# A change to a kernel

A Trainium2 kernel in raw Bass. Each change is traced through the code before it is run; then its result is given, and at the end why.

## The inputs

From the reference program:

~~~python
D_MODEL = 2048
BATCH = 1
SEQ = 1024
DEPTH = 1
DEC_BATCH = 8
DEC_SEQ = 16
PAST_LEN = 1024
CHUNK = 64
WINDOW = 128
WIN_CHUNKS = WINDOW // CHUNK
ATT_WIDTH = D_MODEL // 2
GLA_WIDTH = D_MODEL - ATT_WIDTH
HEAD_DIM = 64
N_HEADS = ATT_WIDTH // HEAD_DIM
N_KV = 4
GQA_REP = N_HEADS // N_KV
N_GLA = 4
GLA_DV = GLA_WIDTH // N_GLA
GLA_DK = GLA_DV // 2
GLA_KW = N_GLA * GLA_DK
GATE_RANK = 16
GATE_TAU = 16.0
EPS = 1e-6
ATT_SCALE = HEAD_DIM ** -0.5
ATT_CACHE = min(WINDOW, PAST_LEN)
IN_SIZES = (ATT_WIDTH, N_KV * HEAD_DIM, N_KV * HEAD_DIM, ATT_WIDTH,
            GLA_KW, GLA_KW, GLA_WIDTH, GLA_WIDTH, GATE_RANK)
IN_TOTAL = sum(IN_SIZES)
SPLITS = tuple(int(s) for s in np.cumsum(IN_SIZES)[:-1])
kernel_name = "hymba_swa_sink_gla_streaming_step"
_drawn_inputs = setup_inputs
def setup_inputs(seed: int = 0) -> dict:
    key = jax.random.key(seed)
    ks = jax.random.split(key, 16)
    f32 = jnp.float32
    nrm = jax.random.normal
    return {
        "x_prompt": nrm(ks[0], (BATCH, SEQ, D_MODEL), f32),
        "x_sample": nrm(ks[1], (DEC_BATCH, DEC_SEQ, D_MODEL), f32),
        "cache_k": nrm(ks[2], (DEPTH, DEC_BATCH, ATT_CACHE, N_KV, HEAD_DIM), f32),
        "cache_v": nrm(ks[3], (DEPTH, DEC_BATCH, ATT_CACHE, N_KV, HEAD_DIM), f32),
        "state_gla": nrm(ks[4], (DEPTH, DEC_BATCH, N_GLA, GLA_DK, GLA_DV), f32) * 0.5,
        "norm_g": 1.0 + 0.02 * nrm(ks[5], (DEPTH, D_MODEL), f32),
        "w_in": nrm(ks[6], (DEPTH, D_MODEL, IN_TOTAL), f32) * D_MODEL ** -0.5,
        "w_gate_up": nrm(ks[7], (DEPTH, GATE_RANK, GLA_KW), f32) * GATE_RANK ** -0.5,
        "b_gate": 0.1 * nrm(ks[8], (DEPTH, GLA_KW), f32),
        "q_norm_g": 1.0 + 0.02 * nrm(ks[9], (DEPTH, HEAD_DIM), f32),
        "k_norm_g": 1.0 + 0.02 * nrm(ks[10], (DEPTH, HEAD_DIM), f32),
        "sinks": 0.5 * nrm(ks[11], (DEPTH, N_HEADS), f32),
        "gla_norm_g": 1.0 + 0.02 * nrm(ks[12], (DEPTH, GLA_DV), f32),
        "w_out": nrm(ks[13], (DEPTH, ATT_WIDTH + GLA_WIDTH, D_MODEL), f32) * (ATT_WIDTH + GLA_WIDTH) ** -0.5,
    }
def setup_inputs(seed=0):
    import zlib
    import numpy as np
    out = dict(_drawn_inputs(seed))
    spreads = {}
    factors = {'q_norm_g': 64.0, 'sinks': 64.0, 'gla_norm_g': 23.926}
    for name, (base, spread) in spreads.items():
        noise = np.random.default_rng([zlib.crc32(name.encode()), seed]).standard_normal(out[name].shape)
        drawn = base * np.exp(spread * noise) if base else spread * noise
        out[name] = __import__('jax').numpy.asarray(drawn.astype(out[name].dtype))
    for name, factor in factors.items():
        out[name] = (out[name] * factor).astype(out[name].dtype)
    return out
~~~

## The kernel

This version passes the check below. Parts that the changes do not touch are left out, as marked.

~~~python
from contextlib import ExitStack
import concourse.bass as bass
from concourse import mybir
P = 128
D_MODEL = 2048
SEQ = 1024
DEC_BATCH = 8
DEC_SEQ = 16
CACHE = 128
HEAD_DIM = 64
N_HEADS = 16
N_KV = 4
GQA = N_HEADS // N_KV
N_GLA = 4
# ... lines 15 to 17 left out
TAU = 16.0
# ... lines 19 to 22 left out
NTP = SEQ // P
# ... lines 24 to 42 left out
LEVELS = (64, 32, 16, 8, 4, 2, 1)
DEC_LEVELS = (8, 4, 2, 1)
# ... lines 45 to 54 left out
M_DIAG = len(LEVELS) * 256
M_SCAN = M_DIAG + 4 * P
M_SCAN_DEC = M_SCAN + 4 * P
M_ALL = M_SCAN_DEC + 4 * P
MASKED = -1.0e30
def project(nc, sem, dram):
    (x_p, x_s, cache_k, cache_v, state, norm_g, w_in, w_up, b_gate, qg, kg, sinks, gla_g, consts, tables,
     win_kp, win_vp, gla_p, win_ks, win_vs, gla_s, h_t, o_t, w_out, y_p, y_s) = dram
    with ExitStack() as ctx:
# ... lines 64 to 71 left out
        work = sb("work", [P, 9216])
        sq_parts = sb("sq_parts", [P, 2 * TN + P], F32R)
        consts_sb = sb("consts_sb", [P, C_MASK0])
        tables_sb = sb("tables_sb", [P, M_ALL], U8)
        w_up_sb = sb("w_up_sb", [LRR + 1, N_GLA * DK])
# ... lines 77 to 97 left out
        banks = [ctx.enter_context(nc.psum_tensor(f"p1_{i}", [P, 512], F32)) for i in range(8)]
# ... lines 99 to 101 left out
        ub = banks[3:8]
# ... lines 103 to 169 left out
        sb_pt = sem("sb_pt")
        sb_s = sem("sb_s")
        sb_w = sem("sb_w")
        sb_xc = sem("sb_xc")
        sb_xt = sem("sb_xt")
        sd_ds = sem("sd_ds")
        sd_gp = sem("sd_gp")
        sd_in = [sem(f"sd_in{i}") for i in range(2)]
        sd_k = sem("sd_k")
        sd_out = [sem(f"sd_out{i}") for i in range(2)]
        sd_q = sem("sd_q")
        sd_up = sem("sd_up")
        sl_a = sem("sl_a")
        sl_b = sem("sl_b")
# ... lines 184 to 190 stand in the diff
        sl_gt = sem("sl_gt")
        sl_ini = sem("sl_ini")
        sl_k = sem("sl_k")
        sl_kt = sem("sl_kt")
        sl_ktok = sem("sl_ktok")
        sl_la = sem("sl_la")
        sl_log = sem("sl_log")
        sl_lr = sem("sl_lr")
        sl_o = sem("sl_o")
        sl_og = sem("sl_og")
        sl_on = sem("sl_on")
        sl_p = sem("sl_p")
        sl_q = sem("sl_q")
        sl_rs = sem("sl_rs")
# ... lines 205 to 210 left out
        sl_vtr = sem("sl_vtr")
        sl_zz = sem("sl_zz")
# ... lines 213 to 247 left out
        def w_raw(j, k, n):
            buf = first_raw if type(j) is int and j == 0 else raw
# ... lines 250 to 253 left out
        def _(sp):
# ... lines 255 to 265 left out
            for half in range(2):
                rows = slice(half * HEAD_DIM, half * HEAD_DIM + HEAD_DIM)
# ... lines 268 to 277 left out
            for half in range(2):
                for gp in range(2):
                    for r in range(GQA):
                        rows = slice(half * HEAD_DIM + r * DEC_SEQ, half * HEAD_DIM + r * DEC_SEQ + DEC_SEQ)
# ... lines 282 to 284 left out
            def load_w(j, col, n):
                for q in range(4):
                    if type(j) is int and j == 1:
# ... lines 288 to 291 left out
            def out_loads():
# ... lines 293 to 304 left out
                def load_pieces(first, last):
                    for p, (q, n, i) in list(enumerate(pieces()))[first:last]:
# ... lines 307 to 316 left out
                for half in range(2):
                    sp.wait_ge(sd_out[half], 16 * N_GLA)
# ... lines 319 to 332 left out
                for g in range(NGRP):
                    for k in range(4 if g == 0 else 0, KT):
# ... lines 335 to 341 left out
                        if piece_after(g, k) is not None:
# ... lines 343 to 347 left out
            def store_item(j, row, n_rows, gates=None):
                for n in range(NG):
# ... lines 350 to 352 left out
                    if gates is None:
# ... lines 354 to 419 left out
        bank_s, bank_t, bank_o = ub[0:2], ub[2:4], ub[4]
        def attend_pe(pe, t, later=0):
            def values():
                pe.wait_ge(sa_v, 16 * t + 16)
                for kt in range(2):
                    for c in range(2):
                        mm = pe.transpose(bank_t[0][:, kt * 256 + c * P:kt * 256 + c * P + P],
                                          a_v[:, c, kt * P:kt * P + P], ident)
                mm.then_inc(sa_vtr, 1)
            def scores(g):
# ... lines 430 to 432 left out
                for half in range(2):
                    rows = slice(half * HEAD_DIM, half * HEAD_DIM + HEAD_DIM)
# ... lines 435 to 438 left out
            def turn(g):
# ... lines 440 to 446 left out
            def outputs(pair):
                pe.wait_ge(sa_pt, 8 * t + (4 * pair + 5))
                pe.wait_ge(sa_out, 2 * t + (pair + 1))
                for kt in range(2):
                    for half in range(2):
                        g = 2 * pair + half
# ... lines 453 to 456 left out
            def at(*stages):
                return lambda: [f(*a) for f, *a in stages]
            stages = {1: at((values,), (scores, 0)), 7: at((scores, 1)), 15: at((turn, 0)), 17: at((scores, 2)),
                      19: at((turn, 1)), 24: at((outputs, 0)), 26: at((scores, 3)), 28: at((turn, 2)),
                      41: at((turn, 3)), 46: at((outputs, 1))}
            return {step + later * (46 - step) // 45: stage for step, stage in stages.items()}
        class attend_act:
            def __init__(self, act):
                self.act = act
            def load(self, t):
                act = self.act
                if type(t) is int and t == 1:
# ... lines 469 to 487 left out
            def exps(self, t, g):
# ... lines 489 to 491 left out
                act.activation(a_es[i], a_sk[i], ACT.Exp).then_inc(sa_e, 1)
                for r in range(GQA):
                    act.activation(a_p[i][:, r, :], a_p[i][:, r, :], ACT.Exp, bias=a_neg[i][:, r:r + 1],
                                   accum_out=a_sum[i][:, r:r + 1]).then_inc(sa_e, 1)
            def copy_probs(self, t, g):
                act = self.act
                if not (type(t) is int and 2 * t + g // 2 == 0):
                    act.wait_ge(sa_o, 2 * t + g // 2)
                for kt in range(2):
                    act.wait_ge(sa_t, 8 * t + (2 * g + kt + 1))
                    act.activation(a_pt[g % 2][:, kt, :], bank_t[kt][:, :], ACT.Copy).then_inc(sa_pt, 1)
            def copy_out(self, t, pair):
                act = self.act
                act.wait_ge(sa_o, 2 * t + (pair + 1))
                act.wait_ge(sa_st, 64 * t + 32 * pair + 16)
                act.activation(a_o, bank_o[:, :], ACT.Copy).then_inc(sa_out, 1)
                act.wait_ge(sa_out, 2 * t + (pair + 2))
                for half in range(2):
                    row = (2 * pair + half) * 256
# ... lines 511 to 513 left out
            def tile(self, t):
                def part_0():
                    self.act.wait_ge(sa_vtr, t + 1)
                    self.act.activation(a_vtok, bank_t[0][:, :].rearrange("p (k n) -> p k n", k=2), ACT.Copy)\
# ... lines 518 to 522 left out
                def part_1():
# ... lines 524 to 527 left out
                    if not (type(t) is int and t == NTP - 1):
# ... lines 529 to 533 left out
        class attend_dve:
# ... lines 535 to 540 left out
            def shift(self, t, g):
# ... lines 542 to 544 left out
                if not (type(t) is int and 4 * t + g < 2):
                    dve.wait_ge(sa_t, 8 * t + (2 * g - 2))
                for r in (0, 2, 1, 3):
                    h = GQA * g + r
                    if r < 2:
                        dve.wait_ge(sa_s, 8 * t + (2 * g + r + 1))
                        dve.nop(nofuse=True)
                    dve.tensor_tensor_reduce(
                        out=a_p[i][:, r, :], in0=bank_s[r % 2][:, (r // 2) * 256:(r // 2) * 256 + 256],
                        in1=a_mask[:, 0, :], scale=1.0, scalar=sink_row[:, h:h + 1], op0=ALU.add, op1=ALU.max,
                        accum_out=a_mx[i][:, r:r + 1]).then_inc(sa_max, 1)
                dve.wait_ge(sa_max, 16 * t + (4 * g + 5))
                dve.tensor_scalar(a_neg[i], a_mx[i], -1.0, None, ALU.mult).then_inc(sa_dv, 1)
                dve.wait_ge(sa_dv, 4 * t + (g + 1))
                dve.tensor_tensor(a_sk[i], sink_row[:, GQA * g:GQA * g + GQA], a_neg[i], ALU.add).then_inc(sa_neg, 1)
            def divide(self, t, g):
# ... lines 561 to 567 left out
                for r in range(GQA):
                    dve.tensor_scalar(a_p[i][:, r, :], a_p[i][:, r, :], a_den[i][:, r:r + 1], None, ALU.mult)\
# ... lines 570 to 581 left out
                    self.dve.tensor_copy(a_mask[:, 0, :], a_mask[:, 1, :]).then_inc(sa_mk, 1)
                    self.divide(t, 3)
                return part_0, part_1, part_2
        def four(x):
            return x.rearrange("p (h n) -> p h n", h=N_GLA)
        l_q, l_k = work[:, 0:512], work[:, 512:1024]
        l_v = work[:, 1024:2048]
        l_vtok = work[:, 2048:3072]
        l_b = work[:, 3072:3584]
        l_e = [work[:, 3584:4096], work[:, 4096:4608]]
        l_z = [work[:, 4608:5120], work[:, 5120:5632]]
        l_att = work[:, 5632:6144]
        l_qe = work[:, 6144:6656]
        l_ktok = work[:, 6656:7168]
# ... lines 596 to 606 stand in the diff
                pe.wait_ge(sl_lr, 16 * t + 16)
                pe.wait_ge(sl_up, 4 * t + 1)
                for h in range(N_GLA):
                    mm = pe.matmul(ub[0][:, h * P:h * P + P], w_up_sb[:, h * P:h * P + P], lr[:, :],
                                   start=True, stop=True)
                mm.then_inc(sl_log, 1)
            def values():
                pe.wait_ge(sl_v, 16 * t + 16)
                pe.wait_ge(sl_on, 4 * t + 1)
                for c in range(8):
# ... lines 617 to 636 stand in the diff
                if i == 1:
# ... lines 638 to 643 stand in the diff
                                   start=True, stop=True)
                mm.then_inc(sl_p, 1)
            def outputs():
                pe.wait_ge(sl_cp, len(LEVELS) * t + len(levels))
                pe.wait_ge(sl_dcp, t + 1)
                pe.wait_ge(sl_vtok, 2 * t + 2)
                for h in range(N_GLA):
                    hs = slice(h * P, h * P + P)
                    out = ub[1 + h // 2][:, (h % 2) * DV:(h % 2) * DV + DV]
                    pe.matmul(out, l_att[:, hs], l_vtok[:, h * DV:h * DV + DV], start=True, stop=False)
                    mm = pe.matmul(out, l_qe[:, hs], l_s[:, h * DV:h * DV + DV], start=False, stop=True)
                    if h % 2:
                        mm.then_inc(sl_o, 1)
                pe.wait_ge(sl_ktok, t + 1)
                for h in range(N_GLA):
                    hs = slice(h * P, h * P + P)
                    mm = pe.matmul(ub[4 * (h // 2)][:, (h % 2) * DV:(h % 2) * DV + DV], l_ktok[:, hs],
                                   l_vtok[:, h * DV:h * DV + DV], start=True, stop=True)
                    if h % 2:
                        mm.then_inc(sl_ds, 1)
            def turn(decoded=False):
                if not decoded:
                    pe.wait_ge(sl_up, 4 * t + 5)
                for c in range(8):
                    if c % 2 == 0:
                        pe.wait_ge(sl_on, 4 * t + (c // 2 + 2))
# ... lines 670 to 679 stand in the diff
                stages[step] = lambda i=i: level(i)
            return stages
        class linear_act:
            def __init__(self, act):
                self.act = act
            def load_lr(self, t):
                self.act.dma_start(lr[0:LRR, :], h_t[LR0:LR0 + LRR, ds(t * P + PAD, P)]).then_inc(sl_lr, 16)
            def load(self, t):
                act = self.act
                cols = ds(t * P + PAD, P)
                act.dma_start(four(l_q), h_t[GQ0:GK0, cols].rearrange("(c p) n -> p c n", p=P)).then_inc(sl_q, 16)
                act.dma_start(four(l_k), h_t[GK0:GV0, cols].rearrange("(c p) n -> p c n", p=P)).then_inc(sl_k, 16)
            def load_v(self, t):
                act = self.act
                if type(t) is int and t == 0:
# ... lines 695 to 697 left out
                act.dma_start(l_v.rearrange("p (c n) -> p c n", c=8),
# ... lines 699 to 707 left out
                act.sem_inc(sl_og, 1)
            def exp(self, t, i, out, in_, scale):
                self.act.activation(out, in_, ACT.Exp, scale=scale / TAU).then_inc(sl_ex, 1)
            def gates(self, t):
                act = self.act
                act.preload_act_table_set("natural_log_exp_and_others")
                act.wait_ge(sl_log, t + 1)
                act.activation(l_e[0], ub[0][:, :], ACT.Abs).then_inc(sl_a, 1)
                act.wait_ge(sl_a, 3 * t + 1)
                act.activation(l_e[0], l_e[0], ACT.Exp, scale=-1.0).then_inc(sl_a, 1)
                act.wait_ge(sl_a, 3 * t + 2)
                act.activation(l_e[0], l_e[0], ACT.Ln, bias=1.0).then_inc(sl_a, 1)
            def values(self, t):
                act = self.act
# ... lines 722 to 727 stand in the diff
                self.exp(t, 0, l_e[0], l_b, 1.0)
                n = DEC_SEQ if dec else P
                act.activation(l_eb[:, 0:4 * P // n], l_b.rearrange("p (m n) -> p m n", n=n)[:, :, n - 1],
                               ACT.Exp, scale=1.0 / TAU).then_inc(sl_eb, 1)
                act.wait_ge(sl_d, (NZ - 1) * t + 1)
                self.exp(t, 1, l_e[1], l_e[1], -1.0)
            def keys(self, t):
                self.act.wait_ge(sl_kt, t + 1)
                self.act.activation(l_ktok, ub[3][:, :], ACT.Copy).then_inc(sl_ktok, 1)
# ... lines 737 to 743 stand in the diff
                for h in range(N_GLA):
                    act.wait_ge(sl_o, 2 * t + (h // 2 + 1))
                    act.activation(l_o[:, h * DV:h * DV + DV], ub[1 + h // 2][:, (h % 2) * DV:(h % 2) * DV + DV],
                                   ACT.Square, accum_out=l_ss[:, h:h + 1]).then_inc(sl_sq, 1)
            def leave(self, t):
                act = self.act
                act.wait_ge(sl_st, 16 * t + 16)
                og = l_og.rearrange("p (h e n) -> p h e n", e=2, n=P)
                for i in range(2):
                    act.wait_ge(sl_gt, 2 * t + (i + 1))
                    bank = ub[3 + i][:, :].rearrange("p (h e n) -> p h e n", e=2, n=P)
                    for e in range(2):
                        act.activation(og[:, 2 * i:2 * i + 2, e, :], bank[:, :, e, :], ACT.Copy,
                                       scale=gn_col[:, e:e + 1]).then_inc(sl_og, 1)
                act.wait_ge(sl_og, 4 * t + 5)
                act.dma_start(o_t[D_MODEL // 2:D_MODEL, ds(t * P, P)].rearrange("(c p) n -> p c n", p=P),
                              l_og.rearrange("p (c n) -> p c n", c=8)).then_inc(sl_st, 16)
            def tile(self, t):
                def part_0():
                    self.gates(t)
                    self.load_lr(t + 1)
                    if not (type(t) is int and t == 0):
                        self.leave(t - 1)
                    self.load_v(t)
                    self.decays(t)
                    self.level(t, 0, LEVELS[0])
                    self.keys(t)
                    for i in range(1, 4):
                        self.level(t, i, LEVELS[i])
                def part_1():
                    self.values(t)
                    for i in range(4, 7):
                        self.level(t, i, LEVELS[i])
                def part_2():
                    self.act.wait_ge(sl_zz, NZ * t + NZ)
                    self.load(t + 1)
                    self.squares(t)
                return part_0, part_1, part_2
        class linear_dve:
            def __init__(self, dve):
                self.dve = dve
            def first(self):
                dve = self.dve
                dve.wait_ge(sb_w, 16 * 5)
                dve.memset(l_s, 0.0).then_inc(sl_ini, 1)
                dve.memset(l_att, 0.0).then_inc(sl_ini, 1)
                dve.memset(lr[:, :], 1.0).then_inc(sl_ini, 1)
# ... lines 791 to 801 stand in the diff
                dve.scalar_tensor_tensor(out=l_e[1], in0=ub[0][:, :], scalar=0.0, in1=l_e[0], op0=ALU.min,
                                         op1=ALU.subtract).then_inc(sl_la, 1)
                dve.wait_ge(sl_la, t + 1)
# ... lines 805 to 811 stand in the diff
                dve.wait_ge(sl_ex, NZ * t + 2)
                dve.wait_ge(sl_k, 16 * t + 16)
                dve.tensor_tensor(l_z[0], l_k, l_e[1], ALU.mult).then_inc(sl_zz, 1)
            def level(self, t, i, s):
                dve = self.dve
                dve.wait_ge(sl_ex, NZ * t + (i + 3))
                if i == 1:
# ... lines 819 to 836 stand in the diff
            def variance(self, t):
                dve = self.dve
                dve.wait_ge(sl_sq, 4 * t + 4)
                dve.tensor_scalar(l_var, l_ss, 1.0 / DV, EPS, ALU.mult, ALU.add).then_inc(sl_var, 1)
            def scale_out(self, t):
                dve = self.dve
                dve.wait_ge(sl_rs, t + 1)
                for h in range(N_GLA):
                    dve.tensor_scalar(l_o[:, h * DV:h * DV + DV],
                                      ub[1 + h // 2][:, (h % 2) * DV:(h % 2) * DV + DV],
                                      l_rstd[:, h:h + 1], None, ALU.mult).then_inc(sl_on, 1)
            def state(self, t):
                dve = self.dve
                dve.wait_ge(sl_eb, t + 1)
                for h in range(N_GLA):
                    dve.wait_ge(sl_ds, 2 * t + (h // 2 + 1))
                    sh = l_s[:, h * DV:h * DV + DV]
                    dve.scalar_tensor_tensor(out=sh, in0=sh, scalar=l_eb[:, h:h + 1],
                                             in1=ub[4 * (h // 2)][:, (h % 2) * DV:(h % 2) * DV + DV],
                                             op0=ALU.mult, op1=ALU.add).then_inc(sl_up, 1)
            def tile(self, t):
                def part_0():
                    self.gates(t)
                    self.level(t, 0, LEVELS[0])
                    for i in range(1, 4):
                        self.level(t, i, LEVELS[i])
                        self.take(t, i - 1, LEVELS[i - 1])
                def part_1():
                    for i in range(4, 7):
                        self.level(t, i, LEVELS[i])
                        self.take(t, i - 1, LEVELS[i - 1])
                def part_2():
                    self.take(t, 6, LEVELS[6])
# ... lines 870 to 873 left out
        def linear_pool(pool, t, levels, n):
            pool.wait_ge(sl_b, t + 1)
            for i, (n, at) in enumerate([(n, n - 1)] + [(2 * s, s - 1) for s in levels]):
                if i:
                    pool.wait_ge(sl_zz, NZ * t + i)
                b = l_b.rearrange("p (m n) -> p m n", n=n)
                pool.tensor_tensor(l_e[(i + 1) % 2].rearrange("p (m n) -> p m n", n=n), b,
                                   b[:, :, at:at + 1].to_broadcast([P, 4 * P // n, n]), ALU.subtract)\
                    .then_inc(sl_d, 1)
        def linear_rstd(pool, t):
            pool.wait_ge(sl_var, t + 1)
            pool.tensor_tensor(l_rstd, l_var, mhalf[:, 0:1].to_broadcast([P, N_GLA]), ALU.pow).then_inc(sl_rs, 1)
        T = NTP
        HALF = DEC_BATCH // 2
        d_s = [work[:, 0:1024], work[:, 4608:5632]]
        d_q = work[:, 3584:4608]
        d_q_own = work[:, 3584:4736].rearrange("p (s m) -> p s m", m=P + DEC_SEQ)[:, :, 0:DEC_SEQ]
        d_k = l_v
        d_bank = ub[3:5]
        class decode_pe:
# ... lines 894 to 901 stand in the diff
            def half(self, h, half):
                pe = self.pe
                out = ub[1 + h // 2][:, (h % 2) * DV:(h % 2) * DV + DV]
                vh = l_vtok[:, h * DV:h * DV + DV]
                if half == 0:
                    pe.wait_ge(sl_cp, len(LEVELS) * T + len(DEC_LEVELS))
                    pe.wait_ge(sl_dcp, T + 1)
                    pe.wait_ge(sl_vtok, 2 * T + 2)
                    pe.wait_ge(sd_q, h + 2)
                    pe.matmul(out, l_att[:, h * P:h * P + P], vh, start=True, stop=False)
                pe.wait_ge(sd_in[half], 16 * (h + 1))
                for i in range(HALF):
                    s = half * HALF + i
                    mm = pe.matmul(out, d_q[:, s * P:s * P + P], d_s[half][:, i * DV:i * DV + DV],
# ... lines 916 to 927 left out
            def out(self):
                def turn():
                    self.pe.wait_ge(sd_up, DEC_BATCH * N_GLA)
                    linear_stages(self.pe, T)[-1](decoded=True)
                return {24: turn}
        class decode_act:
            def __init__(self, act, lin):
                self.act, self.lin = act, lin
# ... lines 936 to 938 left out
                    .then_inc(sd_in[half], 16)
            def store(self, h, half):
                self.act.wait_ge(sd_up, DEC_BATCH * h + HALF * half + HALF)
                self.act.dma_start(gla_s[half * HALF:half * HALF + HALF, h].rearrange("s d e -> d s e"),
                                   d_s[half].rearrange("p (s e) -> p s e", s=HALF)).then_inc(sd_out[half], 16)
            def levels(self):
                act, lin = self.act, self.lin
                def part_0():
                    lin.gates(T)
                    lin.leave(T - 1)
                    lin.load_v(T)
                    act.wait_ge(sl_up, 4 * NTP + 1)
                    act.dma_start(gla_p.rearrange("h d e -> d h e"), l_s.rearrange("p (h e) -> p h e", h=N_GLA))\
                       .then_inc(sd_gp, 16)
# ... lines 953 to 962 stand in the diff
                    self.load(0, 1)
                return part_0, part_1, lambda: None
            def head(self, h):
                def part_0():
                    if h:
                        self.act.wait_ge(sd_out[1], 16 * h)
                        self.load(h, 1)
                def part_2():
                    self.store(h, 1)
                    if h + 1 < N_GLA:
                        self.act.wait_ge(sd_out[0], 16 * (h + 1))
                        self.load(h + 1, 0)
                return part_0, lambda: self.store(h, 0), part_2
            def out(self):
                def part_0():
                    act = self.act
                    act.wait_ge(sd_ds, 4 * N_GLA)
                    for h in range(N_GLA):
                        act.activation(l_o[:, h * DV:h * DV + DV],
                                       ub[1 + h // 2][:, (h % 2) * DV:(h % 2) * DV + DV],
                                       ACT.Square, accum_out=l_ss[:, h:h + 1]).then_inc(sl_sq, 1)
                return part_0, lambda: self.lin.leave(T), lambda: None
            def end(self):
                for half in range(2):
                    self.act.wait_ge(sd_out[half], 16 * N_GLA)
                self.act.wait_ge(sd_gp, 16)
                self.act.wait_ge(sl_st, 16 * (NT + 1))
        class decode_dve:
            def __init__(self, dve, lin):
                self.dve, self.lin = dve, lin
            def levels(self):
                dve, lin = self.dve, self.lin
                def part_0():
                    dve.wait_ge(sl_o, 2 * NTP)
                    dve.memset(l_att, 0.0).then_inc(sl_ini, 1)
                    dve.wait_ge(sl_ini, 4)
                    lin.gates(T, dec=True)
                    lin.level(T, 0, DEC_LEVELS[0])
                    for i in range(1, len(DEC_LEVELS)):
                        lin.level(T, i, DEC_LEVELS[i])
                        lin.take(T, i - 1, DEC_LEVELS[i - 1])
                def part_1():
                    lin.take(T, len(DEC_LEVELS) - 1, DEC_LEVELS[-1])
                    dve.memset(d_q, 0.0).then_inc(sd_q, 1)
                return part_0, part_1, lambda: None
            def head(self, h):
                dve = self.dve
                def part_0():
                    if h:
                        dve.wait_ge(sd_ds, 4 * h)
                    else:
                        dve.wait_ge(sd_q, 1)
                        dve.wait_ge(sl_ktok, T + 1)
                        dve.wait_ge(sl_vtok, 2 * T + 2)
                        dve.wait_ge(sl_eb, T + 1)
                    dve.tensor_copy(d_q_own, l_qe[:, h * P:h * P + P].rearrange("p (s n) -> p s n", n=DEC_SEQ))\
                       .then_inc(sd_q, 1)
                    for s in range(DEC_BATCH):
                        ins = dve.tensor_scalar(d_k[:, s * P:s * P + P], l_ktok[:, h * P:h * P + P],
                                                seq_col[:, s:s + 1], None, ALU.mult)
                    ins.then_inc(sd_k, 1)
                return part_0, lambda: self.update(h, 0), lambda: self.update(h, 1)
            def update(self, h, half):
                dve = self.dve
                for i in range(HALF):
# ... lines 1028 to 1030 left out
                    dve.scalar_tensor_tensor(out=sh, in0=sh, scalar=l_eb[:, m:m + 1],
                                             in1=d_bank[i // 2][:, (i % 2) * DV:(i % 2) * DV + DV],
                                             op0=ALU.mult, op1=ALU.add).then_inc(sd_up, 1)
            def out(self):
                def part_0():
                    self.lin.variance(T)
                    self.lin.scale_out(T)
# ... lines 1038 to 1056 left out
        kb, vb, sb_, pb, nb = ub
        ob = sb_
        def cached_pe(pe, b, first=False):
            def exports():
                pe.wait_ge(sb_in, 16 * 8)
                pe.wait_ge(sa_out, 2 * NTP + 1)
                for i, x in enumerate((b_kp, b_vp, b_kn, b_vn)):
                    for c in range(2):
                        mm = pe.transpose(ub[i][:, c * P:c * P + P], x[:, c, :], ident)
                    mm.then_inc(sb_xt, 1)
            def keys():
# ... lines 1068 to 1074 left out
            def scores():
                pe.wait_ge(sb_ks, b + 1)
                pe.nop(nofuse=True)
                for gp in range(2):
                    for half in range(2):
                        rows = slice(half * HEAD_DIM, half * HEAD_DIM + HEAD_DIM)
# ... lines 1081 to 1083 left out
            def turn():
# ... lines 1085 to 1091 left out
            def outputs():
                pe.wait_ge(sb_cv, 16 * b + 16)
                pe.wait_ge(sb_pc, 2 * b + 2)
                for g in range(N_KV):
                    cols = slice((g // 2) * P + (g % 2) * HEAD_DIM, (g // 2) * P + (g % 2) * HEAD_DIM + HEAD_DIM)
                    dims = slice(g * HEAD_DIM, g * HEAD_DIM + HEAD_DIM)
# ... lines 1098 to 1100 left out
            def first_keys():
                exports()
                pe.wait_ge(sb_xc, 4)
                keys()
            return {12: first_keys if first else keys, 20: scores, 32: turn, 42: outputs}
        class cached_act:
# ... lines 1107 to 1111 left out
            def first(self):
# ... lines 1113 to 1126 left out
                for i in range(4):
                    act.wait_ge(sb_xt, i + 1)
                    act.activation(b_ex[i], ub[i][:, 0:256], ACT.Copy).then_inc(sb_xc, 1)
# ... lines 1130 to 1134 left out
            def sequence(self, b):
                act = self.act
                more = not (type(b) is int and b == DEC_BATCH - 1)
                def part_0():
                    act.wait_ge(sb_kt, b + 1)
                    act.activation(b_ks[:, :, 0:CACHE], kb[:, 0:256].rearrange("p (g n) -> p g n", g=2), ACT.Copy)
                    act.activation(b_vnew, vb[0:DEC_SEQ, 0:256], ACT.Copy).then_inc(sb_ks, 1)
# ... lines 1142 to 1144 left out
                    act.activation(b_es, b_sk, ACT.Exp)
                    for gp in range(2):
                        act.activation(b_p[:, gp, :], sb_[:, gp * KEYS:gp * KEYS + KEYS], ACT.Exp,
                                       bias=b_neg[:, gp:gp + 1], accum_out=b_sum[:, gp:gp + 1]).then_inc(sb_e, 1)
                    act.wait_ge(sb_pt, 2 * b + 1)
                    act.activation(b_ptc, pb[:, 0:256], ACT.Copy).then_inc(sb_pc, 1)
                    act.wait_ge(sb_pt, 2 * b + 2)
                    act.activation(b_ptn, nb[0:DEC_SEQ, 0:256], ACT.Copy).then_inc(sb_pc, 1)
                    act.wait_ge(sb_av, b + 2)
                    act.activation(b_o[:, :, ds(b * DEC_SEQ, DEC_SEQ)],
                                   ob[0:HEAD_DIM, 0:256].rearrange("p (h n) -> p h n", h=N_HEADS), ACT.Copy)\
# ... lines 1156 to 1159 left out
            def last(self):
                self.act.wait_ge(sb_oc, DEC_BATCH)
                self.act.dma_start(o_t[0:D_MODEL // 2, SEQ:TOK].rearrange("(h d) n -> d h n", d=HEAD_DIM), b_o)\
                    .then_inc(sb_w, 16)
                self.act.wait_ge(sb_w, 16 * 5)
        class cached_dve:
# ... lines 1166 to 1170 left out
            def sequence(self, b):
                dve = self.dve
                def part_0():
# ... lines 1174 to 1184 left out
                    dve.tensor_scalar(b_neg, b_mn, -1.0, None, ALU.mult).then_inc(sb_dv, 1)
                    dve.wait_ge(sb_dv, 5 * b + 3)
                    dve.tensor_tensor(b_sk, sink_dec[:, :], b_neg, ALU.add).then_inc(sb_neg, 1)
                def part_1():
# ... lines 1189 to 1193 left out
                    for gp in range(2):
                        dve.tensor_scalar(b_p[:, gp, :], b_p[:, gp, :], b_den[:, gp:gp + 1], None, ALU.mult)\
# ... lines 1196 to 1198 left out
        def _(pool):
# ... lines 1200 to 1209 left out
            pool.tensor_copy(tables_sb[:, :], work[:, 2 * D_MODEL:2 * D_MODEL + M_ALL]).then_inc(s_tables, 1)
# ... lines 1211 to 1215 left out
            with pool.Fori(J_GLA, J_LEV) as j:
                linear_pool(pool, j - J_GLA, LEVELS, P)
                split(pool, j + 1)
                linear_rstd(pool, j - J_GLA)
            linear_pool(pool, T, DEC_LEVELS, DEC_SEQ)
            with pool.Fori(J_LEV + 1, J_LEV + 2 + N_GLA) as j:
                split(pool, j)
            linear_rstd(pool, T)
            with pool.Fori(J_LEV + 2 + N_GLA, 1 + N_ITEMS) as j:
                split(pool, j)
        @block.scalar
        def _(act):
# ... lines 1228 to 1230 left out
            def high_halves(t):
                for b in range(4):
                    act.wait_ge(s_xt, 4 * t + (b + 5))
                    act.activation(x_hi[:, 4 * b:4 * b + 4, t * P:t * P + P],
                                   xt_bank[b][:, :].rearrange("p (k n) -> p k n", k=4), ACT.Copy)\
# ... lines 1236 to 1250 left out
            def item_norm_b(j, n):
# ... lines 1252 to 1255 left out
                act.activation(sq_hi, tmp_a, ACT.Copy).then_inc(s_sqhi, 1)
# ... lines 1257 to 1297 left out
            cached.last()
# ... lines 1299 to 1304 left out
            item_late(J_LEV, item_silu, item_silu, decode.levels())
            for h in range(N_GLA):
                item(J_LEV + 1 + h, item_silu, item_silu, decode.head(h))
            item(J_LEV + 1 + N_GLA, item_silu, item_silu, decode.out())
            with act.Fori(J_LEV + 2 + N_GLA, 1 + N_ITEMS) as j:
                item(j, item_silu, item_silu)
            def high(first, last):
                for p, (q, n, i) in list(enumerate(pieces()))[first:last]:
# ... lines 1313 to 1317 left out
                    act.activation(x_hi[:, 4 * q + 2 * i:4 * q + 2 * i + 2, n * TN:n * TN + TN],
                                   piece_sb[:, p % SLOTS, :, :], ACT.Copy).then_inc(t_mhi, 1)
            def high_w(g, k):
# ... lines 1321 to 1326 left out
                act.activation(o_hi[k % 4], o_raw[k % 4], ACT.Copy).then_inc(t_whi, 1)
# ... lines 1328 to 1334 left out
            for g in range(NGRP):
                for k in range(4 if g == 0 else 0, KT):
                    high_w(g, k)
                    if piece_after(g, k) is not None:
                        high(piece_after(g, k), piece_after(g, k) + 1)
        @block.tensor
        def _(pe):
# ... lines 1342 to 1350 left out
            def item(j, cols, norm=False, norm_before=False, stages={}):
                for n in range(NG):
                    group(j, n, cols, norm, norm_before, stages)
            def group(j, n, cols, norm=False, norm_before=False, stages={}, ks=range(KT)):
                pe.wait_ge(s_staged, NG * j + (n + 1))
                for k in ks:
                    if n * KT + k in stages:
                        stages[n * KT + k]()
# ... lines 1359 to 1364 left out
                    tok = slice(n * TN, n * TN + TN)
# ... lines 1366 to 1395 left out
            group(0, NG - 1, P, stages={(NG - 1) * KT + 7: lambda: sum_squares(0, 0),
# ... lines 1397 to 1403 left out
            item(J_ATT, P, stages=attend_pe(pe, 0))
            with pe.Fori(J_ATT + 1, J_DEC) as j:
                item(j, P, stages=attend_pe(pe, j - J_ATT))
            item(J_DEC, P, stages=cached_pe(pe, 0, True))
            with pe.Fori(J_DEC + 1, J_GLA) as j:
                item(j, P, stages=cached_pe(pe, j - J_DEC))
            item(J_GLA, P, stages=linear_pe(pe, 0, True))
            with pe.Fori(J_GLA + 1, J_GLA + NTP) as j:
                item(j, P, stages=linear_pe(pe, j - J_GLA))
            decode = decode_pe(pe)
            item(J_LEV, P, stages=decode.levels())
            for h in range(N_GLA):
                item(J_LEV + 1 + h, P, stages=decode.head(h))
            item(J_LEV + 1 + N_GLA, P, stages=decode.out())
            with pe.Fori(J_LEV + 2 + N_GLA, 1 + N_ITEMS) as j:
                item(j, P)
            pe.wait_ge(sl_og, 4 * NT + 1)
            def out_chunk(n, g, parity):
                out = [banks[(3 + 3 * parity + t) % 8][:, 0:WCH] for t in range(NG)]
                tok = [slice(n * TN + t * P, n * TN + t * P + P) for t in range(NG)]
                for k in range(KT):
# ... lines 1425 to 1433 left out
                    for t in range(NG):
# ... lines 1435 to 1437 left out
                        elif k == KT - 1:
# ... lines 1439 to 1444 left out
        def _(dve):
# ... lines 1446 to 1454 left out
            def variance(t):
                dve.wait_ge(s_ss, t + 1)
                dve.tensor_scalar(var[:, :], ss[:, t % 2:t % 2 + 1], 1.0 / D_MODEL, EPS, ALU.mult, ALU.add)\
# ... lines 1458 to 1460 left out
            for t in range(NT):
                dve.wait_ge(s_rstd, t + 1)
                dve.scalar_tensor_tensor(out=x_buf[t % 3], in0=x_buf[t % 3], scalar=rstd[:, 0:1],
                                         in1=g_row, op0=ALU.mult, op1=ALU.mult).then_inc(s_xn, 1)
# ... lines 1465 to 1474 left out
            dve.tensor_scalar(gq_col[:, 0:1], gq_col[:, 0:1], HEAD_DIM ** -0.5, None, ALU.mult)\
# ... lines 1476 to 1478 left out
            def staging_free(j, n):
                if not (type(j) is int and j == 0):
                    dve.wait_ge(s_store[n], 16 * j)
            def done(ins):
                ins.then_inc(s_staged, 1)
# ... lines 1484 to 1487 left out
            def scaled(j, n):
                wait_acc(dve, j, n)
                staging_free(j, n)
                done(dve.tensor_scalar(stage[n], acc[n][:, 0:TN], DK ** -0.5, None, ALU.mult))
            def normed(which):
                def run(j, n):
# ... lines 1494 to 1496 left out
                    dve.tensor_scalar(tmp_b, ss_bank[:, 0:TN], 1.0 / HEAD_DIM, EPS, ALU.mult, ALU.add)\
# ... lines 1498 to 1502 left out
                    done(dve.scalar_tensor_tensor(out=stage[n], in0=acc[n][:, 0:TN],
                                                  scalar=gq_col[:, which:which + 1], in1=stage[n],
                                                  op0=ALU.mult, op1=ALU.mult))
                return run
            def gated(prompt_only):
                def run(j, n):
# ... lines 1509 to 1514 left out
                    done(dve.tensor_tensor(stage[n][:, 0:m], stage[n][:, 0:m], tmp_silu[n][:, 0:m], ALU.mult))
# ... lines 1516 to 1564 left out
            item_late(J_LEV, silu, silu_g, decode.levels())
            for h in range(N_GLA):
                item(J_LEV + 1 + h, silu_g, silu_g, decode.head(h))
            item(J_LEV + 1 + N_GLA, silu_g, silu_g, decode.out())
            with dve.Fori(J_LEV + 2 + N_GLA, 1 + N_ITEMS) as j:
                item(j, silu_g, silu_g)
            def low(first, last):
                for p, (q, n, i) in list(enumerate(pieces()))[first:last]:
                    k = 4 * q + 2 * i
                    piece = piece_sb[:, p % SLOTS, :, :]
                    if is_gated_late(q, n):
                        dve.wait_ge(t_dec, 16)
                        dve.wait_ge(t_piece[p % SLOTS], 16 * (p // SLOTS) + 16)
                        dve.tensor_tensor(piece[:, :, TN - P:TN], piece[:, :, TN - P:TN],
                                          o_dec[:, k - KT // 2:k - KT // 2 + 2, :], ALU.mult).then_inc(t_mul, 1)
                    dve.wait_ge(t_mhi, p + 1)
                    m = (slice(None), slice(k, k + 2), slice(n * TN, n * TN + TN))
# ... lines 1582 to 1604 left out
            for g in range(NGRP):
                for k in range(4 if g == 0 else 0, KT):
# ... lines 1607 to 1610 left out
                    if piece_after(g, k) is not None:
# ... lines 1612 to 1622 left out
        def sem(name):
            return ctx.enter_context(nc.semaphore(name))
# ... lines 1625 to 1629 left out
def shape_constants():
# ... lines 1631 to 1635 left out
    mask = np.zeros((P, 2 * P), np.float32)
    mask[:CHUNK, 3 * CHUNK:] = MASKED
    mask[CHUNK:, :CHUNK] = MASKED
    c[:, C_MASK:] = mask
    mask = mask.copy()
    mask[:, :P] = MASKED
    c[:, C_MASK0:C_MASK] = mask
    m = np.zeros((P, M_ALL), np.float32)
    for i, s in enumerate(LEVELS):
        n = P // (2 * s)
        pairs = np.kron(np.eye(n), np.concatenate([np.ones((s, s)), np.zeros((s, s))]))
        m[:, i * 256:i * 256 + 256] = np.tile(pairs, (1, N_GLA))
    m[:, M_DIAG:M_SCAN] = np.tile(np.eye(P), (1, N_GLA))
# ... lines 1649 to 1653 left out
_OUTS = [(1, SEQ, D_MODEL), (DEC_BATCH, DEC_SEQ, D_MODEL),
         (1, 1, CACHE, N_KV, HEAD_DIM), (1, 1, CACHE, N_KV, HEAD_DIM), (1, 1, N_GLA, DK, DV),
         (1, DEC_BATCH, CACHE, N_KV, HEAD_DIM), (1, DEC_BATCH, CACHE, N_KV, HEAD_DIM),
         (1, DEC_BATCH, N_GLA, DK, DV)]
# ... lines 1658 to 1674 left out
~~~

## The check

Each version is built for the chip and then run in the instruction-level simulator with its race detector on. The run must end, and the outputs must be finite and agree with the reference within bounds. A version can fail by a data race, a semaphore race, a deadlock, NaN or inf, wrong values, a read of memory that it has not written, or a refusal by the build. The simulator fills memory that was never written with NaN and refuses most reads of bytes that still belong to an earlier tile.

## Change 1, to the kernel above

~~~diff
--- before.py
+++ after.py
@@ -184,7 +184,7 @@
         sl_cp = sem("sl_cp")
         sl_d = sem("sl_d")
         sl_dcp = sem("sl_dcp")
-        sl_dg = sem("sl_dg")
+        sl_qc = sem("sl_qc")
         sl_ds = sem("sl_ds")
         sl_eb = sem("sl_eb")
         sl_ex = sem("sl_ex")
@@ -596,11 +596,15 @@
         l_s = work[:, 7168:8192]
         l_og = work[:, 8192:9216]
         l_o = l_v
+        QW = P + P // 2
+        l_qz = l_v[:, 0:N_GLA * QW].rearrange("p (h n) -> p h n", h=N_GLA)
         l_eb = small[:, 40:72]
         l_ss, l_var, l_rstd = small[:, 76:80], small[:, 80:84], small[:, 84:88]
         NZ = 2 + len(LEVELS)
         def halves(x, s):
             return x.rearrange("p (n two s) -> p n two s", two=2, s=s)
+        def last_bank(i, pair):
+            return ub[4 - i % 2] if pair else ub[0]
         def linear_stages(pe, t, dec=False):
             levels = DEC_LEVELS if dec else LEVELS
             def logits():
@@ -617,20 +621,20 @@
                     mm = pe.transpose(ub[1 + c // 4][:, (c % 4) * P:(c % 4) * P + P], l_v[:, c * P:c * P + P], ident)
                     if c % 4 == 3:
                         mm.then_inc(sl_vtr, 1)
-            def diagonal():
-                pe.wait_ge(sl_q, 16 * t + 16)
-                pe.wait_ge(sl_k, 16 * t + 16)
-                pe.wait_ge(sl_la, t + 1)
-                for h in range(N_GLA):
-                    hs = slice(h * P, h * P + P)
-                    mm = pe.matmul(ub[0][:, hs], l_k[:, hs], l_q[:, hs], start=True, stop=True)
-                mm.then_inc(sl_dg, 1)
             def keys():
                 pe.wait_ge(sl_zz, NZ * t + 2)
                 pe.wait_ge(sl_og, 4 * t + 1)
                 for h in range(N_GLA):
                     mm = pe.transpose(ub[3][:, h * P:h * P + P], l_z[0][:, h * P:h * P + P], ident)
                 mm.then_inc(sl_kt, 1)
+            def last(i):
+                pe.wait_ge(sl_k, 16 * t + 16)
+                pe.wait_ge(sl_qc, t + 1)
+                pe.wait_ge(sl_la, t + 1)
+                for h in range(N_GLA):
+                    mm = pe.matmul(last_bank(i, h // 2)[:, (h % 2) * QW:(h % 2) * QW + QW], l_k[:, h * P:h * P + P],
+                                   l_qz[:, h, :], start=True, stop=True)
+                mm.then_inc(sl_p, 1)
             def level(i):
                 s = levels[i]
                 pe.wait_ge(sl_zz, NZ * t + (i + 3))
@@ -638,6 +642,9 @@
                     pe.wait_ge(sl_ktok, t + 1)
                 if i >= 2:
                     pe.wait_ge(sl_cp, len(LEVELS) * t + (i - 1))
+                if i == len(levels) - 1:
+                    last(i)
+                    return
                 for h in range(N_GLA):
                     z = l_z[(i + 1) % 2][:, h * P:h * P + P]
                     mm = pe.matmul(ub[4 - i % 2][:, h * 64:h * 64 + 64], z, halves(z, s)[:, :, 1, :],
@@ -670,10 +677,10 @@
                     mm = pe.transpose(ub[3 + c // 4][:, (c % 4) * P:(c % 4) * P + P], l_o[:, c * P:c * P + P], ident)
                     if c % 4 == 3:
                         mm.then_inc(sl_gt, 1)
-            return logits, values, diagonal, keys, level, outputs, turn
+            return logits, values, keys, level, outputs, turn
         def linear_pe(pe, t, first=False):
-            logits, values, diagonal, keys, level, outputs, _ = linear_stages(pe, t)
-            stages = {6: logits, 14: diagonal, 22: keys, 30: values, 47: outputs}
+            logits, values, keys, level, outputs, _ = linear_stages(pe, t)
+            stages = {6: logits, 22: keys, 30: values, 47: outputs}
             if not first:
                 stages[9] = linear_stages(pe, t - 1)[-1]
             for i, step in enumerate((23, 25, 28, 32, 35, 38, 42)):
@@ -722,6 +729,8 @@
                 for i in range(2):
                     act.wait_ge(sl_vtr, 2 * t + (i + 1))
                     act.activation(l_vtok[:, i * 512:i * 512 + 512], ub[1 + i][:, :], ACT.Copy).then_inc(sl_vtok, 1)
+                act.wait_ge(sl_q, 16 * t + 16)
+                act.activation(l_qz[:, :, 0:P], four(l_q), ACT.Copy).then_inc(sl_qc, 1)
             def decays(self, t, dec=False):
                 act = self.act
                 act.wait_ge(sl_b, t + 1)
@@ -737,7 +746,8 @@
             def level(self, t, i, s):
                 self.act.wait_ge(sl_d, (NZ - 1) * t + (i + 2))
                 e = halves(l_e[i % 2], s)
-                self.act.activation(e[:, :, 0, :], e[:, :, 0, :], ACT.Exp, scale=-1.0 / TAU)
+                if s > 1:
+                    self.act.activation(e[:, :, 0, :], e[:, :, 0, :], ACT.Exp, scale=-1.0 / TAU)
                 self.exp(t, i + 2, e[:, :, 1, :], e[:, :, 1, :], 1.0)
             def squares(self, t):
                 act = self.act
@@ -791,11 +801,6 @@
                 dve.wait_ge(sl_ini, 3)
                 dve.sem_inc(sl_up, 1)
                 dve.sem_inc(sl_on, 1)
-            def copy_diagonal(self, t):
-                dve = self.dve
-                dve.wait_ge(sl_dg, t + 1)
-                dve.nop(nofuse=True)
-                dve.copy_predicated(l_att, tables_sb[:, M_DIAG:M_DIAG + 512], ub[0][:, :]).then_inc(sl_dcp, 1)
             def gates(self, t, dec=False):
                 dve = self.dve
                 dve.wait_ge(sl_a, 3 * t + 3)
@@ -805,7 +810,6 @@
                 m = M_SCAN_DEC if dec else M_SCAN
                 dve.tensor_tensor_scan(l_b, tables_sb[:, m:m + 512], l_e[1], 0.0, ALU.mult, ALU.add)\
                    .then_inc(sl_b, 1)
-                self.copy_diagonal(t)
                 dve.wait_ge(sl_ex, NZ * t + 1)
                 dve.wait_ge(sl_q, 16 * t + 16)
                 dve.tensor_tensor(l_qe, l_q, l_e[0], ALU.mult).then_inc(sl_zz, 1)
@@ -819,18 +823,44 @@
                     dve.wait_ge(sl_kt, t + 1)
                 if i >= 2:
                     dve.wait_ge(sl_p, len(LEVELS) * t + (i - 1))
+                if s == 1:
+                    dve.wait_ge(sl_vtr, 2 * t + 2)
+                    odd = [x.rearrange("p (h n two) -> p h n two", h=N_GLA, two=2)[:, :, :, 1] for x in (l_q, l_e[i % 2])]
+                    dve.tensor_tensor(l_qz[:, :, P:QW], odd[0], odd[1], ALU.mult).then_inc(sl_zz, 1)
+                    return
                 z, e, q, k = (halves(x, s) for x in (l_z[(i + 1) % 2], l_e[i % 2], l_q, l_k))
                 dve.tensor_tensor(z[:, :, 0, :], k[:, :, 0, :], e[:, :, 0, :], ALU.mult)
                 dve.tensor_tensor(z[:, :, 1, :], q[:, :, 1, :], e[:, :, 1, :], ALU.mult).then_inc(sl_zz, 1)
+            def take_last(self, t, i, m):
+                dve = self.dve
+                for pair in range(2):
+                    att = l_att[:, pair * 256:pair * 256 + 256]
+                    bank = last_bank(i, pair)[:, 0:2 * QW].rearrange("p (h n) -> p h n", h=2)
+                    ins = dve.copy_predicated(att.rearrange("p (h n two) -> p h n two", h=2, two=2)[:, :, :, 1],
+                                              tables_sb[:, m + pair * P:m + pair * P + P]
+                                              .rearrange("p (h n) -> p h n", h=2), bank[:, :, P:QW])
+                ins.then_inc(sl_cp, 1)
+                dve.wait_ge(sl_cp, len(LEVELS) * t + (i + 1))
+                dve.nop(nofuse=True)
+                for pair in range(2):
+                    att = l_att[:, pair * 256:pair * 256 + 256]
+                    bank = last_bank(i, pair)[:, 0:2 * QW].rearrange("p (h n) -> p h n", h=2)
+                    mask = tables_sb[:, M_DIAG + pair * 256:M_DIAG + pair * 256 + 256]
+                    ins = dve.copy_predicated(att.rearrange("p (h n) -> p h n", h=2),
+                                              mask.rearrange("p (h n) -> p h n", h=2), bank[:, :, 0:P])
+                ins.then_inc(sl_dcp, 1)
             def take(self, t, i, s):
                 dve = self.dve
                 if i:
                     dve.wait_ge(sl_cp, len(LEVELS) * t + i)
-                else:
-                    dve.wait_ge(sl_dcp, t + 1)
+                elif not (type(t) is int and t == 0):
+                    dve.wait_ge(sl_dcp, t)
                 dve.wait_ge(sl_p, len(LEVELS) * t + (i + 1))
                 dve.nop(nofuse=True)
                 m = LEVELS.index(s) * 256
+                if s == 1:
+                    self.take_last(t, i, m)
+                    return
                 dve.copy_predicated(halves(l_att, s)[:, :, 1, :],
                                     tables_sb[:, m:m + 256].rearrange("p (n s) -> p n s", s=s),
                                     ub[4 - i % 2][:, 0:256].rearrange("p (n s) -> p n s", s=s)).then_inc(sl_cp, 1)
@@ -894,8 +924,8 @@
             def __init__(self, pe):
                 self.pe = pe
             def levels(self):
-                logits, values, diagonal, keys, level, _, _ = linear_stages(self.pe, T, dec=True)
-                stages = {3: logits, 6: linear_stages(self.pe, T - 1)[-1], 12: diagonal, 18: keys, 32: values}
+                logits, values, keys, level, _, _ = linear_stages(self.pe, T, dec=True)
+                stages = {3: logits, 6: linear_stages(self.pe, T - 1)[-1], 18: keys, 24: values}
                 for i, step in enumerate((20, 22, 25, 28)):
                     stages[step] = lambda i=i: level(i)
                 return stages
@@ -953,10 +983,11 @@
                     lin.decays(T, dec=True)
                     lin.level(T, 0, DEC_LEVELS[0])
                     lin.keys(T)
-                    for i in range(1, len(DEC_LEVELS)):
+                    for i in range(1, len(DEC_LEVELS) - 1):
                         lin.level(T, i, DEC_LEVELS[i])
+                    lin.values(T)
+                    lin.level(T, len(DEC_LEVELS) - 1, DEC_LEVELS[-1])
                 def part_1():
-                    lin.values(T)
                     act.wait_ge(sl_zz, NZ * T + 2 + len(DEC_LEVELS))
                     act.wait_ge(sl_p, len(LEVELS) * T + len(DEC_LEVELS))
                     self.load(0, 0)
~~~

### Trace

1. The diff, hunk by hunk.
- `sl_dg` is replaced by `sl_qc`; the semaphore count is unchanged.
- `QW = 192`; `l_qz` is a view of columns 0:768 of `l_v` (work 1024:1792); `last_bank` gives `ub[0]` for pair 0 and `ub[4 - i % 2]` for pair 1.
- PE `diagonal()` is removed. `last(i)` is added: it reads `l_k` and `l_qz`, writes two banks and increments `sl_p`. `level` branches to it for the last level.
- The PE step tables lose `diagonal`; decode `values` moves from 32 to 24.
- ACT `values` gains a copy of `l_q` into `l_qz` with `sl_qc`. ACT `level` skips the first-half Exp when `s` is 1.
- DVE `copy_diagonal` is removed. DVE `level` gets an `s == 1` branch writing `l_qz[:, :, 128:192]`. `take_last` is added, and `take(0)` waits `sl_dcp` at `t`.
- ACT decode `levels` moves `lin.values(T)` ahead of the last level.

2. Shapes and banks. One head takes 192 fp32 columns and two heads take 384, inside a 512-column bank, so each matmul stays in one bank. For `i = 6` the pair-1 bank is `ub[4]`; for decode `i = 3` it is `ub[3]`. The predicated copies use [128, 2, 64] and [128, 2, 128] for output, mask and data alike. The mask slice `m + pair * P` spans two heads of 64, which fits the 256 columns of a level. These shapes agree.

3. Is the algebra preserved? At `s = 1` the reference position is the even one of each pair, so the key factor is exp(0) = 1, and raw `l_k` serves. The odd query is multiplied by `l_e[i % 2]`, whose second half `self.exp(t, i + 2, ...)` still exponentiates. The even columns are left raw, and the odd slice in `level` never reads them. The first 128 columns give k·q, taken only on the diagonal. The values agree.

4. Who writes `l_qz`, and is `l_v` free by then? ACT waits `sl_vtr` at 2t+1 and 2t+2 before its copy; DVE has `dve.wait_ge(sl_vtr, 2 * t + 2)`. Both follow the PE transposes that read `l_v`. PE waits `sl_zz` at 9t+9 for the DVE part and `sl_qc` at t+1 for the ACT part. Later `squares` writes `l_o` (the same bytes) after `sl_o`, which PE raises after `last`. Closed by `act.wait_ge(sl_o, 2 * t + (h // 2 + 1))`.

5. Are the new PSUM banks free? `ub[0]` held logits; ACT's Abs read is finished before `sl_a`, DVE's read before `sl_la`, and `last` waits `sl_la`. `ub[4]` held level 4, and `sl_cp` at 7t+5 covers takes 0 to 4. In decode `ub[3]` held level 1, and `sl_cp` at 7T+2 covers takes 0 and 1. Afterwards `outputs` rewrites `ub[0]` and `ub[4]`, but first waits `sl_cp` at 7t+7 and `sl_dcp` at t+1, the latter raised by the final copy of `take_last`. No bank conflict appears here.

6. Counts. `sl_p` still rises once per level. `sl_cp` rises once in `take_last`, giving 7 per tile, and `sl_dcp` once. `take(0)` of tile 3 waits `sl_dcp >= 3`, raised by tiles 0 to 2. DVE overwrites `l_att` at tile t only after `sl_p` at 7t+1, raised by a PE instruction behind the earlier `outputs`. The two passes of `take_last` write overlapping `l_att` bytes and are separated by `dve.wait_ge(sl_cp, ...)`. The counts fit.

7. Does decode lock? ACT does levels 0, 1, 2 before `values`. PE runs levels at 20 and 22, then `values` at 24, then 25 and 28. ACT's wait on `sl_vtr` is met at 24, which needs `sl_v` from `load_v(T)`, issued earlier in the same part, and `sl_on` at 4T+1, from the earlier scaling. Level 3 at 28 follows. No cycle is visible.

8. Which waits went with `diagonal`? It read `l_q` and `l_k` at step 14, and DVE's `copy_diagonal` waited on it before the first `sl_zz` of the tile. Thus `sl_zz` at NZ*t+NZ proved that PE had finished with `l_k`. The PE read of `l_k` is now in `last(6)` at step 42. Who next writes `l_k`? ACT `part_2`: `self.act.wait_ge(sl_zz, NZ * t + NZ)` and then `self.load(t + 1)`, which DMAs into `l_q` and `l_k`.

9. With numbers, NZ = 9. In tile 0, DVE raises `sl_zz` to 9 by the level-6 product into `l_qz`. PE `level(6)` waits `sl_zz >= 0 + 6 + 3 = 9`, then `last` reads `l_k` four times. ACT's load for tile 1 also waits `sl_zz >= 9`. Both are released by the same increment. In tile 3 both wait 36; in tile 7 both wait 72, the DMA being that for decode. No `sl_p`, `sl_cp` or `sl_o` wait stands before the load; `squares`, which does wait `sl_o`, comes after it.

10. Could something between the ACT parts order the load behind PE? ACT's `item` is left out. A wait for the item's third accumulation before `part_2` would do it, as that ends after step 47. The printed DVE side speaks against such a layout: DVE `part_2` holds `take(t, 6, ...)`, whose `sl_cp` the PE stage at 47 needs before that group's last matmuls, so DVE cannot wait for group 2 before its `part_2`. If ACT's parts stand alike, group 1 is the most it has seen, ending before step 32. The explicit `sl_zz` wait also suggests that nothing stronger precedes. DMA and engines run independently, so the Trainium skill gives no order except a semaphore.

11. Is `l_q` exposed too? Its ACT copy precedes level 6's Exp on ACT's strict FIFO, whose `sl_ex` DVE awaits before the ninth `sl_zz`; DVE's own read raises it. So `l_q` is covered, and only `l_k` is not. In decode, `part_1` waits `sl_p` at 7T+4 before `self.load(0, 0)` overwrites work 0:1024, so that path is ordered, as the prompt path is not.

12. Weighing. Shapes, banks, counts and arithmetic hold. The fault is the moved PE read of `l_k` against the next tile's `l_k` DMA, unordered from tile 0 on. Wrong values would need the DMA to land ahead of the matmuls; the race detector should report the lack of order first. The forecast is a data race in SBUF, with the unseen ACT `item` as the remaining doubt.

Verdict before the run: it fails with a data race (chance of passing: 12 in 100).

### Result

The version failed with a data race.

~~~text
RaceCondition: Single-core race (core 0)
READ(work) without proper synchronization with prior op WRITE(work) that updates sl_k to 32, but this READ only waited on sl_k >= 16. The prior op is SDMA packets on HWDGE queue of Activation (qActDynamicHW) engines 0,1,2,3,4,5,6,7,8,9,10,11,12,13,14,15 (#102 on engine 0).
Prior Instruction I-2087 : ACT DMACopy out=[dt.float32@work_set+512:[[9216, 128], [128, 4], [1, 128]]] in=[dt.float32@h_t_set+3932416:[[1280, 128], [163840, 4], [1, 128]]] queue=qActDynamicHW mode=Copy oob_is_err=True cce_op=AluOpType.bypass single_packet=False ant_dge_precooked=True  update:S[sl_k]+=16
Current Instruction I-5232 :  PE Matmult wait:S[sl_la]>=1 out=[dt.float32@p1_3_set:[[512, 128], [1, 192]]] in=[dt.float32@work_set+1024:[[9216, 128], [1, 192]], dt.float32@work_set+512:[[9216, 128], [1, 128]]] start_tensor_calc=True stop_tensor_calc=True tile_size=(128, 128) tile_position=(0, 0) 
~~~

## Trying a fix

Steps 8 and 9 found it. The DMA I-2087, raising `sl_k` to 32, fills `work` columns 512:1024, `l_k`, for tile 1; I-5232, tile 0's first `last(6)` matmul into `ub[0]` (`p1_3`), reads them after waiting only 16. ACT must wait for `sl_p` at 7t+7 before `self.load(t + 1)`.

~~~diff
--- before.py
+++ after.py
@@ -787,4 +787,5 @@
                 def part_2():
                     self.act.wait_ge(sl_zz, NZ * t + NZ)
+                    self.act.wait_ge(sl_p, len(LEVELS) * t + len(LEVELS))
                     self.load(t + 1)
                     self.squares(t)
~~~

The last matmul of `last(6)` raises `sl_p` to 7t+7, so all four reads of `l_k` precede the load. PE also waits `sl_qc` there, covering ACT's copy of `l_q`. The wait asks for PE step 42, while `squares`, next on ACT, already asks for step 47, so no new deadlock is likely. Decode has its own `sl_p` wait. What remains is a fault in the new banks or strided predicated copies that the early stop hid. Chance of passing: 84 in 100.

The patched version passed the check.

The pass confirms that ordering the refill behind `sl_p` removes the reported race; the patched version was not run on a chip. The patch cures the fault and keeps all of the change. It gives up the overlap of tile t+1's `l_q` load with the level-6 matmuls, though `sl_zz` alone covers that buffer; only the `l_k` load needs the new wait. Since `level(6)` itself waits `sl_zz` at 9t+9, the kept wait adds no order.

## Why change 1 failed

The rule, which the message applies: a compute read by one engine and a DMA write of the same bytes issued by another engine need a semaphore path between them. Before the change, `copy_diagonal` gave it, by waiting on `sl_dg` before the tile's first `sl_zz`.

On a chip the result could be wrong: the Trainium skill's architecture page calls unsynchronised concurrent access a real hazard. Tile 1's keys could enter tile 0's scores (not run).

The trace in hindsight. The forecast was right. Steps 8 and 9 decided it, and they hold. Step 10 rested on the left-out ACT `item` and guessed that no stronger wait comes before `part_2`; the message settles that for tile 0. Step 4 relied on printed waits for `l_qz`, and the later pass reports nothing against them.

To carry over. When a read moves to a later stage and its old handshake is removed, recount what lets the next writer, here a DMA, refill that buffer: some wait before the refill must be met only by an increment ordered after the moved read has finished. The increment that starts the reader is not enough.
